# A change to a kernel

A Trainium2 kernel in raw Bass. Each change is traced through the code before it is run; then its result is given, and at the end why.

## The inputs

From the reference program:

~~~python
D_MODEL = 1024
BATCH = 1
SEQ = 1024
DEPTH = 2
GRID_W = 64
D_MIX = 1024
EPS = 1e-6
POOL_WIDTH = 256
POOL_WINDOWS = (2, 4, 8, 16)
POOL_GROUPS = 4
POOL_GDIM = POOL_WIDTH // POOL_GROUPS
ATTN_HEADS = 8
ATTN_KV_HEADS = 2
HEAD_DIM = 64
ATTN_GROUP = ATTN_HEADS // ATTN_KV_HEADS
ATTN_WIDTH = ATTN_HEADS * HEAD_DIM
KV_WIDTH = ATTN_KV_HEADS * HEAD_DIM
Q_BLOCK = 128
ROPE_THETA = 10000.0
GDN_HEADS = 4
GDN_DK = 64
GDN_DV = 64
GDN_QK_WIDTH = GDN_HEADS * GDN_DK
GDN_WIDTH = GDN_HEADS * GDN_DV
GDN_CONV = 5
GDN_CHUNK = 64
N_DIR = 2
D_FF = 2816
FFN_CONV = 3
IN_SIZES = (POOL_WIDTH, ATTN_WIDTH, KV_WIDTH, KV_WIDTH, GDN_QK_WIDTH, GDN_QK_WIDTH, GDN_WIDTH, GDN_WIDTH, N_DIR * GDN_HEADS, N_DIR * GDN_HEADS)
D_IN = sum(IN_SIZES)
kernel_name = "hybrid_pool_gqa_gdn_encoder"
_drawn_inputs = setup_inputs
def setup_inputs(seed: int = 0) -> dict:
    key = jax.random.key(seed)
    ks = jax.random.split(key, 20)
    f32 = jnp.float32
    nrm = lambda k, shape, scale: jax.random.normal(k, shape, f32) * scale
    x = jax.random.normal(ks[0], (BATCH, SEQ, D_MODEL), f32)
    pre_mix_norm = 1.0 + nrm(ks[1], (DEPTH, D_MODEL), 0.02)
    post_mix_norm = 1.0 + nrm(ks[2], (DEPTH, D_MODEL), 0.02)
    pre_ffn_norm = 1.0 + nrm(ks[3], (DEPTH, D_MODEL), 0.02)
    post_ffn_norm = 1.0 + nrm(ks[4], (DEPTH, D_MODEL), 0.02)
    w_in = nrm(ks[5], (DEPTH, D_MODEL, D_IN), D_MODEL ** -0.5)
    pool_w = nrm(ks[6], (DEPTH, POOL_GROUPS, POOL_GDIM, POOL_GDIM), POOL_GDIM ** -0.5)
    pool_scale = 1.0 + nrm(ks[7], (DEPTH, POOL_WIDTH), 0.1)
    q_norm = 1.0 + nrm(ks[8], (DEPTH, HEAD_DIM), 0.02)
    k_norm = 1.0 + nrm(ks[9], (DEPTH, HEAD_DIM), 0.02)
    gdn_conv = nrm(ks[10], (DEPTH, GDN_CONV, 2 * GDN_QK_WIDTH + GDN_WIDTH), GDN_CONV ** -0.5)
    gdn_a_log = jnp.log(jax.random.uniform(ks[11], (DEPTH, N_DIR, GDN_HEADS), f32, 1.0, 16.0))
    dt = jnp.exp(jax.random.uniform(ks[12], (DEPTH, N_DIR, GDN_HEADS), f32, jnp.log(0.001), jnp.log(0.1)))
    gdn_dt_bias = dt + jnp.log(-jnp.expm1(-dt))
    gdn_norm = 1.0 + nrm(ks[13], (DEPTH, GDN_DV), 0.02)
    w_out = nrm(ks[14], (DEPTH, D_MIX, D_MODEL), D_MIX ** -0.5)
    w_up = nrm(ks[15], (DEPTH, D_MODEL, 2 * D_FF), D_MODEL ** -0.5)
    ffn_conv = nrm(ks[16], (DEPTH, FFN_CONV, 2 * D_FF), FFN_CONV ** -0.5)
    w_down = nrm(ks[17], (DEPTH, D_FF, D_MODEL), D_FF ** -0.5)
    return {"x": x, "pre_mix_norm": pre_mix_norm, "post_mix_norm": post_mix_norm, "pre_ffn_norm": pre_ffn_norm, "post_ffn_norm": post_ffn_norm, "w_in": w_in, "pool_w": pool_w, "pool_scale": pool_scale, "q_norm": q_norm, "k_norm": k_norm, "gdn_conv": gdn_conv, "gdn_a_log": gdn_a_log, "gdn_dt_bias": gdn_dt_bias, "gdn_norm": gdn_norm, "w_out": w_out, "w_up": w_up, "ffn_conv": ffn_conv, "w_down": w_down}
def setup_inputs(seed=0):
    import zlib
    import numpy as np
    out = dict(_drawn_inputs(seed))
    spreads = {}
    factors = {'post_ffn_norm': 3.478, 'q_norm': 8.0, 'k_norm': 8.0, 'gdn_norm': 4.722}
    for name, (base, spread) in spreads.items():
        noise = np.random.default_rng([zlib.crc32(name.encode()), seed]).standard_normal(out[name].shape)
        drawn = base * np.exp(spread * noise) if base else spread * noise
        out[name] = __import__('jax').numpy.asarray(drawn.astype(out[name].dtype))
    for name, factor in factors.items():
        out[name] = (out[name] * factor).astype(out[name].dtype)
    return out
~~~

## The kernel

This version passes the check below. Parts that the changes do not touch are left out, as marked.

~~~python
from contextlib import ExitStack
import numpy as np
import concourse.bass as bass
from concourse import mybir
F32 = mybir.dt.float32
F32R = mybir.dt.float32r
ACT = mybir.ActivationFunctionType
ALU = mybir.AluOpType
AX = mybir.AxisListType
P = 128
DEPTH, T, D = 2, 1024, 1024
KT = D // P
HALF = T // 2
EPS = 1e-6
HD = 64
NQT = 4
NCH = 16
CH = 64
NDP = 4
FT = 22
PARTS = FT // 2
POOL_T, Q_T, K_T, V_T, GK_T, GQ_T, GV_T, Z_T = 0, 2, 6, 7, 8, 10, 12, 14
# ... lines 23 to 25 left out
MIX_T = 8
# ... lines 27 to 30 left out
RING = 3
# ... lines 32 to 36 left out
def _plan():
    uses, jobs, at = [0] * 4, [0] * 4, {}
    def add(name, pair, job, times=1):
        at[name] = (pair, uses[pair], jobs[pair])
# ... lines 41 to 46 left out
    def job(name):
        add(name, 2 + flip[0], True)
        flip[0] ^= 1
    for u in range(6, N_IN):
        add(("in", u), u % 2, False)
        for name in MIX_JOBS.get(u, []):
            job(name)
# ... lines 54 to 60 stand in the diff
        job(("gn", pr))
    for u in range(N_OUT):
        add(("out", u), u % 2, False)
# ... lines 64 to 71 left out
MIX_JOBS = {
    8: [("hn", 0)],
    9: [("hn", 1), ("hn", 2), "gp"],
    10: [("hn", 3), ("bc", 0), ("bc", 1)],
    11: [("hn", 4), ("bc", 2), ("bc", 3)],
    12: [("rope", 4), ("gram", 0), ("gram", 1)],
# ... lines 78 to 88 stand in the diff
    with ExitStack() as ctx:
        KB = 1024
        base = 1152
        R1, R2, R3, RW = base, base + 64 * KB, base + 128 * KB, base + 160 * KB
        RC = RW + 36 * KB
        cursor = [RC]
        def at(name, shape, dt, off):
            return nc.alloc_sbuf_tensor_at(name, shape, dt, offset=off)
        def small(name, shape, dt=F32):
            n = int(np.prod(shape[1:])) * 4
            off = cursor[0]
# ... lines 100 to 111 stand in the diff
        decayed = at("decayed", [P, NDP, CH], F32, R2 + 4 * KB * K_T + 2 * KB)
        v_new = at("v_new", [P, 2, NDP, CH], F32, R2 + 4 * KB * V_T)
        h = at("h", [P, KT, T], F32, R3)
        att = at("att", [P, NDP * NCH, CH], F32, R3)
        ng = at("ng", [P, NDP * NCH, CH], F32, R3 + 16 * KB)
        sys_ = at("sys", [P, CH, CH], F32, R3 + 16 * KB)
        tt = at("tt", [P, NDP * NCH, CH], F32, R3 + 16 * KB)
        of = at("of", [P, NDP, NCH, CH], F32, R3 + 16 * KB)
# ... lines 120 to 123 left out
        nsq, nacc, nrs, nxf = proj[:, 0:2, :], proj[:, 2, :], proj[:, 3, :], proj[:, 4:6, :]
# ... lines 125 to 136 left out
        ident, bones, perm = (cst[:, i * P:(i + 1) * P] for i in range(3))
        ones = cst[:, 3 * P:4 * P]
        selbc = cst[:, 4 * P:8 * P].rearrange("p (d m) -> p d m", d=NDP)
# ... lines 140 to 145 left out
        gb = small("gb", [P, T])
        gp = small("gp", [P, 8, NCH])
        glt = small("glt", [P, NCH, NDP])
        skb = small("skb", [P, NDP, NCH])
        skg = small("skg", [P, NDP, NCH])
        beta_i = small("beta_i", [P, CH])
        beta_n = small("beta_n", [P, CH])
        sneg = small("sneg", [P, 1])
# ... lines 154 to 165 stand in the diff
        assert cursor[0] <= 229368, cursor[0]
        ps = nc.alloc_psum_tensor("ps", [P, 8, HALF], F32)
        def sem(name):
            return ctx.enter_context(nc.semaphore(name))
# ... lines 170 to 176 left out
        unit_done = [sem(f"unit_done{s}") for s in range(RING)]
        pair_free = [sem(f"pair_free{q}") for q in range(4)]
# ... lines 179 to 184 stand in the diff
        sq_added = sem("sq_added")
        rs_ready = sem("rs_ready")
        xf_ready = sem("xf_ready")
# ... lines 188 to 214 left out
        t_back = sem("t_back")
# ... lines 216 to 227 left out
        y_ready = sem("y_ready")
        rinv_ready = sem("rinv_ready")
# ... lines 230 to 237 stand in the diff
        su_ready = sem("su_ready")
        st_ready = sem("st_ready")
        ot_ready = sem("ot_ready")
# ... lines 241 to 253 left out
        def pair_before(layer, name, extra=0):
            q, n, _ = USE[name]
            return pair_free[q], layer * PAIR_USES[q] + n + extra
        def job_at(layer, name, extra=0):
            q, _, n = USE[name]
            return job_done[q], layer * PAIR_JOBS[q] + n + extra + 1
        def pair_after(layer, name):
            return pair_before(layer, name, 1)
        def banks(name):
            q = USE[name][0]
            return ps[:, 2 * q:2 * q + 2, :].rearrange("p a t -> p (a t)")
        def bank(q, half):
# ... lines 266 to 271 stand in the diff
            return vec[:, bass.ds(V_FCONV + 3 * which * FT + 3 * f + tap, 1)]
        def down_jobs(layer, q, parts):
            return layer * PAIR_JOBS[q] + USE[("down", q - 2)][2] + 4 * parts
        def inst(dp, t):
            return dp * NCH + (t if dp < 2 else NCH - 1 - t)
        block = ctx.enter_context(nc.Block())
        @block.sync
        def _(sp):
# ... lines 280 to 289 left out
                sp.dma_start(stg[:, s, :], weights[bass.ds(row, 1)].rearrange("a p n -> (a p) n"))\
                  .then_inc(w_loaded[s], 16)
# ... lines 292 to 298 stand in the diff
                sp.wait_ge(x_lo_odd, 12 * layer + 4)
                sp.wait_ge(x_lo_even, 12 * layer + 4)
                sp.dma_start(proj[:, 0:2, :], tables).then_inc(tab_in, 16)
                with sp.Fori(0, 4) as it:
# ... lines 303 to 307 left out
                for d in range(2):
                    sp.dma_start(b_dram[d], gb[32 * d:32 * d + 4, :]).then_inc(b_out, 16)
                sp.wait_ge(b_out, 32 * (layer + 1))
                sp.dma_start(beta_i[:], b_dram.rearrange("d r (c f) -> (d r c) f", f=CH)).then_inc(b_back, 16)
                for pr in range(2):
                    sp.wait_ge(*pair_after(layer, ("gram", pr)))
# ... lines 314 to 323 left out
                for d in range(2):
                    for e in range(2):
                        sp.dma_start(tt[64 * e:64 * e + 64, 32 * d:32 * d + 32, :],
                                     t_dram[d * 64 + e * 32:d * 64 + e * 32 + 32].rearrange("i p f -> p i f"))\
                          .then_inc(t_back, 16)
                sp.wait_ge(y_ready, 8 * (layer + 1))
# ... lines 330 to 332 left out
                sp.wait_ge(h_out, 32 * layer + 16)
# ... lines 334 to 340 stand in the diff
                    for j in range(RING):
                        load(layer, 1, 14 + j, it, RING)
                sp.wait_ge(h_out, 32 * layer + 32)
# ... lines 344 to 350 stand in the diff
        def _(pool):
# ... lines 352 to 356 left out
            def x_lo_tiles(layer, n, src):
                for k in range(1, KT, 2):
# ... lines 359 to 364 stand in the diff
                x_lo_tiles(layer, 0, lambda k: nxf[:, k % 2, :])
# ... lines 366 to 396 left out
                for gi in range(2):
# ... lines 398 to 413 left out
                    for r, S in ((slice(0, 64), B), (slice(64, P), A)):
# ... lines 415 to 420 left out
                        pool.tensor_tensor(S, S, edge[r, gi, 0:1].to_broadcast([64, T]), ALU.mult)
                        pool.drain()
# ... lines 423 to 428 stand in the diff
                for dp in range(NDP):
                    pool.tensor_tensor(kg[:, dp * NCH:(dp + 1) * NCH, :],
                                       proj[:, GK_T + dp % 2, :].rearrange("p (c f) -> p c f", f=CH),
# ... lines 432 to 434 left out
                    split_lo(layer, 1, u)
# ... lines 436 to 446 stand in the diff
                s, n = unit(stream, u, it, stride)
# ... lines 448 to 453 left out
            def square(layer, norm, k, src):
                act.wait_ge(sq_added, 32 * layer + 8 * norm + (k - 1 if norm or k >= 2 else 0))
                sq = late_work if norm == 3 else proj
# ... lines 457 to 463 stand in the diff
                act.wait_ge(s, v)
                act.activation(row, banks(name), ACT.Ln, scale=1.0 / D, bias=eps1[:, 0:1])\
                    .then_inc(pair_free[USE[name][0]], 1)
                act.drain()
                act.activation(row, row, ACT.Exp, scale=-0.5).then_inc(rs_ready, 1)
            def x_hi_norm(layer, sub):
                for k in range(KT):
                    act.wait_ge(xf_ready, 16 * layer + 8 * sub + k + 1)
# ... lines 472 to 474 left out
            with act.Fori(0, DEPTH) as layer:
# ... lines 476 to 590 left out
                vt = banks("vt").rearrange("p (a e f) -> p a e f", a=8, e=2)
                act.activation(va[:, :, 0, 0:HD], vt[:, :, 0, :], ACT.Copy)
# ... lines 593 to 598 stand in the diff
                    act.activation(prob[:, kt % 2, :], bank_pair(1 + kt % 2), ACT.Exp, scale=HD ** -0.5)\
                       .then_inc(prob_ready, 1)
                def first_of_next(n):
                    act.wait_ge(score_ready, 8 * n + 9)
                    act.wait_ge(pv_done, 8 * n + 7)
                    act.activation(prob[:, 0, :], bank_pair(1), ACT.Exp, scale=HD ** -0.5).then_inc(prob_ready, 1)
                def head(i, e, ahead):
# ... lines 606 to 619 left out
                    act.activation(rinv[r, :], rinv[r, :], ACT.Exp, scale=-1.0).then_inc(rinv_ready, 1)
# ... lines 621 to 627 left out
                for g in range(2):
                    s, v = job_at(layer, ("pool", g))
                    act.wait_ge(s, v)
                    act.activation(proj[:, POOL_T + g, :], banks(("pool", g)), ACT.Copy,
# ... lines 632 to 641 stand in the diff
                       .then_inc(pair_free[USE[("u", dp)][0]], 1)
# ... lines 643 to 645 left out
                for t in range(NCH):
# ... lines 647 to 661 stand in the diff
                    act.wait_ge(s, v)
                    r = of[:, 2 + g, :, :].rearrange("p c f -> p (c f)")
                    act.activation(r, banks(("gn", g)), ACT.Ln, scale=1.0 / HD, bias=eps1[:, 0:1])\
                       .then_inc(pair_free[USE[("gn", g)][0]], 1)
                    act.drain()
                    act.activation(r, r, ACT.Exp, scale=-0.5).then_inc(ors, 1)
                act.wait_ge(y_ready, 8 * (layer + 1))
# ... lines 669 to 672 left out
                for u in range(N_OUT):
# ... lines 674 to 678 left out
                    act.wait_ge(sq_added, 32 * layer + 8 + u - 1)
                    act.activation(nsq[:, u % 2, :], banks(("out", u)), ACT.Square).then_inc(sq_ready, 1)
# ... lines 681 to 716 left out
        def _(dve):
# ... lines 718 to 722 left out
            def wait_job(layer, name):
                dve.wait_ge(*job_at(layer, name))
            def norm_col(norm, k):
                return vec[:, V_NORM + 8 * norm + k:V_NORM + 8 * norm + k + 1]
            def add_squares(layer, norm, work):
                sq, acc = work[:, 0:2, :], work[:, 2, :]
                dve.wait_ge(sq_ready, 32 * layer + 8 * norm + 2)
                dve.tensor_tensor(acc, sq[:, 0, :], sq[:, 1, :], ALU.add).then_inc(sq_added, 2)
                for k in range(2, KT):
                    dve.drain()
                    dve.wait_ge(sq_ready, 32 * layer + 8 * norm + k + 1)
                    dve.tensor_tensor(acc, acc, sq[:, k % 2, :], ALU.add).then_inc(sq_added, 1)
# ... lines 735 to 738 left out
            def norm_x(layer, sub):
                dve.wait_ge(rs_ready, 4 * layer + 2 * sub + 1)
                for k in range(KT):
                    if k >= 2:
                        x_hi_before = 24 * layer + 16 * sub + k - 1
                        if k % 2 == 0:
                            x_lo_tile(layer, 2 * sub, k - 2, nxf[:, 0, :])
                            dve.drain()
# ... lines 747 to 752 stand in the diff
            def combine(layer, sub, rs):
                dve.wait_ge(rs_ready, 4 * layer + 2 * sub + 2)
                dve.wait_ge(h_back, 16 * (2 * layer + sub + 1))
# ... lines 756 to 773 stand in the diff
                    for j in range(RING):
# ... lines 775 to 778 left out
                        for n, tap in enumerate((0, 1, 3, 4)):
# ... lines 780 to 782 left out
                            ins = dve.scalar_tensor_tensor(tile[:, a:b], acc[:, a + tap - 2:b + tap - 2], w,
                                                           tile[:, a:b], ALU.mult, ALU.add)
                        ins.then_inc(pair_free[j], 1)
# ... lines 786 to 788 left out
                dve.tensor_scalar(u_, e_, 1.0, None, ALU.add).then_inc(gate_u, 1)
# ... lines 790 to 823 left out
                    tile, swapped = proj[:, HN_TILES[j], :], banks(("rope", j))
# ... lines 825 to 829 left out
                    dve.tensor_tensor(tile, tile, swapped, ALU.add).then_inc(free(("rope", j)), 1)
                def by_chunk(ap):
                    return ap.rearrange("p (c f) -> p c f", f=CH)
# ... lines 833 to 868 left out
                for pr in range(2):
                    dve.drain()
                    wait_job(layer, ("gram", pr))
                    for dp in (pr, 2 + pr):
                        i = slice(dp * NCH, (dp + 1) * NCH)
                        ins = dve.tensor_tensor(ng[:, i, :], by_chunk(banks(("gram", pr))), (ng if dp < 2 else att)[:, i, :], ALU.mult)
# ... lines 875 to 878 left out
                for pr in range(2):
                    wait_job(layer, ("kq", pr))
                    for dp in (pr, 2 + pr):
                        i = slice(dp * NCH, (dp + 1) * NCH)
                        ins = dve.tensor_tensor(att[:, i, :], by_chunk(banks(("kq", pr))), att[:, i, :], ALU.mult)
                    ins.then_inc(free(("kq", pr)), 1)
# ... lines 885 to 892 left out
                def q_lo_split(i, e, n):
                    r = slice(64 * e, 64 * e + 64)
# ... lines 895 to 905 stand in the diff
                                      mask8[0:8].unsqueeze(2).to_broadcast([8, 8, P]), ALU.mult).then_inc(mrow_ready, 1)
# ... lines 907 to 917 left out
                dve.tensor_copy(kb[64:72].rearrange("p e (a b) -> p (e a) b", b=P), ones[64:72, :].unsqueeze(1).to_broadcast([8, 16, P]))\
                   .then_inc(kv_ready, 1)
# ... lines 920 to 931 stand in the diff
                    dve.tensor_tensor(proj[r, bass.ds(Q_T + i, 1), :].rearrange("p a t -> p (a t)"),
# ... lines 933 to 958 stand in the diff
                dve.wait_ge(*pair_after(layer, ("u", NDP - 2)))
                dve.wait_ge(sc_exp, layer + 1)
                dve.memset(state[:, 0], 0.0).then_inc(st_ready, 1)
                for t in range(NCH):
# ... lines 963 to 966 left out
                    dve.tensor_tensor(v_new[:, t % 2], u_all[:, t], by_dp(0), ALU.subtract).then_inc(vnew_ready, 1)
                    if t < NCH - 1:
                        dve.wait_ge(su_ready, (NCH - 1) * layer + t + 1)
                        dve.tensor_tensor(state[:, (t + 1) % 2], decayed[:], by_dp(1), ALU.add).then_inc(st_ready, 1)
                dve.wait_ge(ot_out, NCH * (layer + 1))
                for gi in range(2):
                    dve.tensor_tensor(of[:, gi], of[:, gi], of[:, 2 + gi], ALU.add).then_inc(osum, 1)
                for k in (0, 2, 4):
                    x_lo_tile(layer, 1, k, proj[:, Y_TILES[k], :])
                for gi in range(2):
                    dve.wait_ge(ors, 2 * layer + gi + 1)
                    o = of[:, gi].rearrange("p c f -> p (c f)")
                    dve.scalar_tensor_tensor(o, o, vec[:, V_GN:V_GN + 1], of[:, 2 + gi].rearrange("p c f -> p (c f)"), ALU.mult, ALU.mult)
                    dve.drain()
                    dve.tensor_tensor(proj[:, Z_T + gi, :], proj[:, Z_T + gi, :], o, ALU.mult).then_inc(ygdn, 1)
# ... lines 982 to 988 stand in the diff
                def conv3(which, f, buf):
                    acc = bank_pair(which)
                    dve.scalar_tensor_tensor(buf[:, 1:T], acc[:, 0:T - 1], ffn_tap(f, which, 0), buf[:, 1:T], ALU.mult, ALU.add)
                    dve.drain()
                    dve.scalar_tensor_tensor(buf[:, 0:T - 1], acc[:, 1:T], ffn_tap(f, which, 2), buf[:, 0:T - 1], ALU.mult, ALU.add)\
                       .then_inc(pair_free[which], 1)
                def up_part(p, par, first=False):
                    for b in range(2):
# ... lines 997 to 1006 left out
                        dve.tensor_tensor(pr_[:, b, :], cg[:, b, :], cv[:, b, :], ALU.mult).then_inc(prod_done, 1)
# ... lines 1008 to 1028 left out
        def _(pe):
            def wait_free(layer, name, extra=0):
                pe.wait_ge(*pair_before(layer, name, extra))
# ... lines 1032 to 1056 left out
            def wide_job(layer, name, lhsT, rhs, owed_slot=None):
                wait_free(layer, name)
                q = USE[name][0]
                for half in range(2):
                    ins = pe.matmul(bank(q, half), lhsT, rhs[:, halves(half)], start=True, stop=True)
                    if half == 0 and owed_slot is not None:
                        ins.then_inc(unit_done[owed_slot], 1)
                ins.then_inc(job_done[q], 1)
            def per_head(products):
                for n, (lhsT, rhs, out, r) in enumerate(products):
                    if n == 0:
                        ins = pe.matmul(out[:], lhsT(2), rhs, start=True, stop=True)
                    else:
                        ins = pe.matmul(out[r], lhsT(1), rhs, start=True, stop=True)
                return ins
            def chunk_job(layer, name, operands, order=range(NCH)):
                wait_free(layer, name)
                q = USE[name][0]
                products = []
                for c in order:
                    for e in range(2):
                        r = slice(64 * e, 64 * e + 64)
# ... lines 1079 to 1091 stand in the diff
                    wait_free(layer, name)
                    q = USE[name][0]
                    for c in range(NCH):
                        for e in range(2):
                            ins = pe.matmul(bank(q, 0)[64 * e:64 * e + 64, 8 * c:8 * c + 8], gb[:, cols(c)], selt[:, e, :],
                                            start=True, stop=True)
                    ins.then_inc(job_done[q], 1)
                    return
                if name == "vt":
                    wait_free(layer, name)
                    q = USE[name][0]
                    pe.wait_ge(*pair_after(layer, ("in", IN_ORDER.index(V_T))))
                    for a in range(8):
                        ins = pe.matmul(bank(q, a // 4)[:, (a % 4) * P:(a % 4 + 1) * P], proj[:, V_T, a * P:(a + 1) * P], ident,
                                        start=True, stop=True)
                    ins.then_inc(job_done[q], 1)
                    return
                kind, j = name
                if kind == "hn":
                    pe.wait_ge(hsq_ready, 9 * layer + j + 1)
                    wide_job(layer, name, bones, wk[:, j % 3, :])
# ... lines 1113 to 1119 stand in the diff
                    chunk_job(layer, name, lambda r, c: (lambda n: proj[r, GK_T + j, cols(c, n)], proj[r, GK_T + j, cols(c)]))
                elif kind == "kq":
                    pe.wait_ge(hn_done, 9 * layer + 4)
                    chunk_job(layer, name, lambda r, c: (lambda n: proj[r, GK_T + j, cols(c, n)], proj[r, GQ_T + j, cols(c)]))
                elif kind in ("ktok", "vtok"):
                    t = (GK_T if kind == "ktok" else GV_T) + j
                    pe.wait_ge(silu_done, 6 * (layer + 1))
# ... lines 1127 to 1133 stand in the diff
                        project(layer, 0, j, j, it, RING, filling=0 if j == 0 else None)
                for u in range(6, N_IN):
# ... lines 1136 to 1142 stand in the diff
                    if pairs == 1 or qt >= 2:
                        pe.wait_ge(smax_used, 8 * n + qt - (pairs - 1))
                    for half in range(2):
                        ins = pe.matmul(bank(qt % pairs, half), qa[:, e, qt * P:(qt + 1) * P], ka[:, e, halves(half)], start=True, stop=True)
                    ins.then_inc(smax_ready, 1)
                def transpose_maxima(e, n):
                    pe.wait_ge(smax_used, 8 * n + 8)
                    pe.matmul(ps[0:8, 0, 0:P], nmax[:, e, :], ident, start=True, stop=True).then_inc(mt_ready, 1)
                def values(e, n, kt):
# ... lines 1152 to 1154 left out
                    for half in range(2):
                        ins = pe.matmul(bank(3, half), va[:, kt, e, :], prob[:, kt % 2, halves(half)], start=(kt == 0), stop=(kt == 7))
                    ins.then_inc(pv_done, 1)
# ... lines 1158 to 1182 left out
                pe.wait_ge(kv_ready, 2 * layer + 1)
                pe.wait_ge(*pair_after(layer, ("in", 15)))
# ... lines 1185 to 1195 stand in the diff
                with pe.Fori(0, NQT - 1) as i:
                    head(i, 0, False)
                    head(i, 1, False)
# ... lines 1199 to 1218 stand in the diff
                pairs = [(dp, slice(64 * e, 64 * e + 64), slice(dp * CH, (dp + 1) * CH)) for dp in range(NDP) for e in range(2)]
                for t in range(NCH):
                    if t >= 2:
                        pe.wait_ge(ot_out, NCH * layer + t - 1)
# ... lines 1223 to 1228 stand in the diff
                                  for dp, r, c in pairs]).then_inc(su_ready, 1)
# ... lines 1230 to 1247 stand in the diff
                        wait_free(layer, "gate", f)
                        project(layer, 1, u + 2 * b, 0, it, stride, filling=2 if (stride == 0 and b == 0) else None,
# ... lines 1250 to 1252 left out
                def down(p, par, u, it=0, stride=0, owed=False):
# ... lines 1254 to 1257 left out
                    for m in range(KT):
# ... lines 1259 to 1261 left out
                        for b in range(2):
                            if m == 0 and b == 1:
                                wait_weights(layer, 1, u + 1, it, stride)
                            for n, (w, x) in enumerate(((wh, 0), (wh, 1), (wl, 0))):
                                for half in range(2):
                                    ins = pe.matmul(bank(q, half), w[:, (u + b) % RING, c], hid[:, 2 * par + b, x, halves(half)],
# ... lines 1268 to 1284 left out
    bones = (p[:, None] // HD == p[None, :] // HD).astype(np.float32)
    perm = (p[:, None] == (p ^ 16)[None, :]).astype(np.float32)
    ones = np.ones((P, P), np.float32)
    selbc = np.zeros((P, NDP, P), np.float32)
# ... lines 1289 to 1303 left out
    axis, half, n = f // 32, f // 16 % 2, f % 16
# ... lines 1305 to 1322 left out
        cols = np.full(64, -1)
# ... lines 1324 to 1340 left out
    cols = _in_columns()
# ... lines 1342 to 1354 left out
    order = [up[:, i] for i in (0, FT, 1, FT + 1)]
# ... lines 1356 to 1406 left out
~~~

## The check

Each version is built for the chip and then run in the instruction-level simulator with its race detector on. The run must end, and the outputs must be finite and agree with the reference within bounds. A version can fail by a data race, a semaphore race, a deadlock, NaN or inf, wrong values, a read of memory that it has not written, or a refusal by the build. The simulator fills memory that was never written with NaN and refuses most reads of bytes that still belong to an earlier tile. The race detector takes semaphore waits and drains, with what follows from them, as order. Queue order serves between TensorE's matmuls and transposes, except in the row-tile case below; on another engine it does not order a compute instruction's write after an earlier compute instruction's read, whatever the distance. It also counts as data races, when nothing orders them, two engines on one PSUM bank and 32-partition quadrant, reads included; two matmuls from different row tiles of one tiling mode into one bank and quadrant; and two Pool instructions in which different Q7 cores both read or both write the same 16 partitions, the cores being counted from each operand's start partition. A wait on an engine's compute instruction covers its earlier compute instructions. Most reads of SBUF or PSUM bytes last written under another tensor's name are refused, padding included.

## Change 1, to the kernel above

~~~diff
--- before.py
+++ after.py
@@ -54,7 +54,6 @@
     for g in range(2):
         job(("pool", g))
     for dp in range(NDP):
-        job(("egq", dp))
         job(("u", dp))
         job(("w", dp))
     for pr in range(2):
@@ -78,11 +77,13 @@
     13: [("hn", 5), ("hn", 6), ("kq", 0), ("kq", 1)],
     14: [("rope", 5), ("rope", 6), ("ktok", 0), ("ktok", 1), ("hn", 7)],
     15: [("rope", 7), ("hn", 8), ("vtok", 0), ("vtok", 1), ("rope", 8)],
-    16: ["vt"],
+    16: ["vt", ("egq", 0), ("egq", 1), ("egq", 2), ("egq", 3)],
 }
 USE, PAIR_USES, PAIR_JOBS = _plan()
 HN_TILES = [GK_T, GK_T + 1, GQ_T, GQ_T + 1, K_T, Q_T, Q_T + 1, Q_T + 2, Q_T + 3]
 CONST_COLS = 9 * P + 24
+H_POOL = [1, 3, 5]
+H_VECTOR = [k for k in range(KT) if k not in H_POOL]
 PADW = 16
 OWED_SLOT = (N_OUT + 3) % RING
 def build(nc, x_in, weights, vecs, pool_w, consts, tables, edges_in, out, h_dram, n_dram, t_dram, b_dram):
@@ -100,12 +101,12 @@
             cursor[0] += (n + 31) // 32 * 32
             return at(name, shape, dt, off)
         xs = at("xs", [P, 2, KT, T], F32R, R1)
-        qg = at("qg", [P, NDP * NCH, CH], F32, R1 + 48 * KB)
+        qg = at("qg", [P, NDP * NCH, CH], F32, R1 + 32 * KB)
         pad = at("pad", [P, 2, T + 2 * PADW], F32, R1)
         tr = at("tr", [P, CH, CH], F32, R1 + 16 * KB)
         u_all = at("u_all", [P, NCH, NDP, CH], F32, R1)
         wt = at("wt", [P, NDP * NCH, CH], F32, R1 + 16 * KB)
-        kg = at("kg", [P, NDP * NCH, CH], F32, R1 + 32 * KB)
+        kg = at("kg", [P, NDP * NCH, CH], F32, R1 + 48 * KB)
         proj = at("proj", [P, 16, T], F32, R2)
         hid = at("hid", [P, 4, 2, T], F32R, R2)
         state = at("state", [P, 2, NDP, CH], F32, R2 + 4 * KB * K_T)
@@ -154,12 +155,9 @@
         eps1 = small("eps1", [P, 1])
         eps64 = small("eps64", [P, 1])
         nmax = small("nmax", [P, 2, 8])
-        pad_at = cursor[0]
-        bv = small("bv", [P, T])
-        kbg = small("kbg", [P, T])
-        egq = small("egq", [P, T])
-        wk = at("wk", [P, 3, T], F32, pad_at)
-        ocp = kbg
+        opnd = small("opnd", [P, 3, T])
+        wk = opnd
+        ocp = opnd[:, 1, :]
         started = small("started", [P, 3])
         TMP = 600
         tmp = small("solve_tmp", [P, TMP])
@@ -179,6 +177,8 @@
         job_done = {2: sem("job_done2"), 3: sem("job_done3")}
         h_in = sem("h_in")
         h_tiles = sem("h_tiles")
+        h_pool = sem("h_pool")
+        mixed = sem("mixed")
         h_out = sem("h_out")
         h_back = sem("h_back")
         sq_ready = sem("sq_ready")
@@ -230,8 +230,7 @@
         sc_ready = sem("sc_ready")
         sc_exp = sem("sc_exp")
         qg_ready = sem("qg_ready")
-        bv_ready = sem("bv_ready")
-        kbg_ready = sem("kbg_ready")
+        opnd_ready = sem("opnd_ready")
         kg_ready = sem("kg_ready")
         ws_ready = sem("ws_ready")
         vnew_ready = sem("vnew_ready")
@@ -266,6 +265,14 @@
             return ps[:, 2 * q + half, :]
         def halves(half):
             return slice(half * HALF, (half + 1) * HALF)
+        def h_tile(subs, k):
+            if k in H_POOL:
+                return h_pool, len(H_POOL) * subs + H_POOL.index(k) + 1
+            return h_tiles, len(H_VECTOR) * subs + H_VECTOR.index(k) + 1
+        def cols(c, n=1):
+            return slice(c * CH, (c + n) * CH)
+        def flat(ap):
+            return ap.rearrange("p a f -> p (a f)")
         def bank_pair(q):
             return ps[:, 2 * q:2 * q + 2, :].rearrange("p a t -> p (a t)")
         def ffn_tap(f, which, tap):
@@ -292,7 +299,8 @@
             with sp.Fori(0, DEPTH) as layer:
                 for u in range(RING):
                     load(layer, 0, u)
-                sp.wait_ge(h_tiles, 16 * layer + KT)
+                sp.wait_ge(h_tiles, 10 * layer + 5)
+                sp.wait_ge(h_pool, 6 * layer + 3)
                 sp.dma_start(vec[:], vecs[bass.ds(layer, 1)].rearrange("a p n -> (a p) n")).then_inc(vec_in, 16)
                 sp.dma_start(pw[:].rearrange("p a n -> p (a n)"), pool_w[bass.ds(layer, 1)].rearrange("a p n -> (a p) n")).then_inc(vec_in, 16)
                 sp.dma_start(h_dram, h[:]).then_inc(h_out, 16)
@@ -334,7 +342,8 @@
                 sp.dma_start(h[:], h_dram).then_inc(h_back, 16)
                 for u in range(RING, 13):
                     load(layer, 1, u)
-                sp.wait_ge(h_tiles, 16 * layer + 2 * KT)
+                sp.wait_ge(h_tiles, 10 * layer + 10)
+                sp.wait_ge(h_pool, 6 * layer + 6)
                 sp.dma_start(h_dram, h[:]).then_inc(h_out, 16)
                 load(layer, 1, 13)
                 with sp.Fori(0, (N_S2 - 14) // RING) as it:
@@ -344,7 +353,8 @@
                 sp.wait_ge(hid_lo, FT * layer + FT)
                 sp.wait_ge(hid_hi, FT * layer + FT)
                 sp.dma_start(h[:], h_dram).then_inc(h_back, 16)
-            sp.wait_ge(h_tiles, 16 * DEPTH + KT)
+            for k in H_VECTOR[-1], H_POOL[-1]:
+                sp.wait_ge(*h_tile(2 * DEPTH, k))
             sp.dma_start(out, h[:]).then_inc(out_done, 16)
             sp.wait_ge(out_done, 16)
         @block.gpsimd
@@ -359,6 +369,10 @@
                     pool.wait_ge(x_hi, 24 * layer + 8 * n + k + 1)
                     pool.tensor_tensor(xs[:, 1, k, :], src(k), xs[:, 0, k, :].bitcast(F32), ALU.subtract)\
                         .then_inc(x_lo_odd, 1)
+            def add_mixed(layer, sub):
+                for n, k in enumerate(H_POOL):
+                    pool.wait_ge(mixed, 3 * (2 * layer + sub) + n + 1)
+                    pool.tensor_tensor(h[:, k, :], h[:, k, :], proj[:, MIX_T + k, :], ALU.add).then_inc(h_pool, 1)
             with pool.Fori(0, DEPTH) as layer:
                 for u in range(2):
                     split_lo(layer, 0, u)
@@ -423,6 +437,7 @@
                         ins = pool.tensor_tensor(tile[r], S, tile[r], ALU.subtract)
                     ins.then_inc(pooled, 1)
                 pool.drain()
+                pool.wait_ge(y_ready, 8 * (layer + 1))
                 pool.wait_ge(sc_exp, layer + 1)
                 for pr in range(2):
                     pool.wait_ge(*pair_after(layer, ("ktok", pr)))
@@ -436,11 +451,13 @@
                 x_lo_tiles(layer, 1, lambda k: proj[:, Y_TILES[k], :])
                 for u in range(2, 10):
                     split_lo(layer, 1, u)
+                add_mixed(layer, 0)
                 x_lo_tiles(layer, 2, lambda k: nxf[:, k % 2, :])
                 split_lo(layer, 1, 10)
                 with pool.Fori(0, (N_S2 - 11) // RING) as it:
                     for j in range(RING):
                         split_lo(layer, 1, 11 + j, it, RING)
+                add_mixed(layer, 1)
         @block.scalar
         def _(act):
             def split_hi(layer, stream, u, it=0, stride=0):
@@ -457,7 +474,7 @@
                 act.activation(sq[:, k % 2, :], src, ACT.Square).then_inc(sq_ready, 1)
             def squares_of_h(layer, sub):
                 for k in range(KT):
-                    act.wait_ge(h_tiles, 16 * layer + 8 * sub + k + 1)
+                    act.wait_ge(*h_tile(2 * layer + sub, k))
                     square(layer, 2 * sub, k, h[:, k, :])
             def rsqrt_row(layer, name, row=nrs):
                 s, v = job_at(layer, name)
@@ -593,6 +610,11 @@
                 act.activation(va[:, :, 1, HD:P], vt[:, :, 1, :], ACT.Copy).then_inc(pair_free[USE["vt"][0]], 1)
                 for part in range(2):
                     q_hi_split(0, 1, part)
+                for dp in range(NDP):
+                    s, v = job_at(layer, ("egq", dp))
+                    act.wait_ge(s, v)
+                    act.activation(flat(qg[:, dp * NCH:(dp + 1) * NCH, :]), banks(("egq", dp)), ACT.Exp)\
+                       .then_inc(pair_free[USE[("egq", dp)][0]], 1)
                 def probabilities(n, kt):
                     act.wait_ge(score_ready, 8 * n + kt + 1)
                     act.wait_ge(pv_done, 8 * n + kt - 1 if kt else 8 * n)
@@ -632,10 +654,6 @@
                                    scale=vec[:, V_PSCALE + g:V_PSCALE + g + 1])\
                        .then_inc(pair_free[USE[("pool", g)][0]], 1)
                 for dp in range(NDP):
-                    s, v = job_at(layer, ("egq", dp))
-                    act.wait_ge(s, v)
-                    act.wait_ge(qg_ready, 4 * layer + dp)
-                    act.activation(egq[:], banks(("egq", dp)), ACT.Exp).then_inc(pair_free[USE[("egq", dp)][0]], 1)
                     s, v = job_at(layer, ("u", dp))
                     act.wait_ge(s, v)
                     act.activation(u_all[:, :, dp, :], banks(("u", dp)).rearrange("p (c f) -> p c f", f=CH), ACT.Copy)\
@@ -647,15 +665,14 @@
                     act.wait_ge(ot_ready, NCH * layer + t + 1)
                     for d, c in ((0, t), (1, NCH - 1 - t)):
                         ins = act.activation(of[:, 2 * d:2 * d + 2, c, :],
-                                             ps[:, 2 + t % 2, 128 * d:128 * d + 128].rearrange("p (a f) -> p a f", f=CH),
+                                             ps[:, 2 + 2 * d:4 + 2 * d, (t % 2) * CH:(t % 2 + 1) * CH],
                                              ACT.Copy)
                     ins.then_inc(ot_out, 1)
                 for u in range(2):
                     split_hi(layer, 1, u)
-                osq = (kbg, bv)
                 for g in range(2):
                     act.wait_ge(osum, 2 * layer + g + 1)
-                    act.activation(osq[g][:], of[:, g, :, :].rearrange("p c f -> p (c f)"), ACT.Square)\
+                    act.activation(opnd[:, g, :], of[:, g, :, :].rearrange("p c f -> p (c f)"), ACT.Square)\
                        .then_inc(osq_ready, 1)
                 for g in range(2):
                     s, v = job_at(layer, ("gn", g))
@@ -747,6 +764,8 @@
                         else:
                             dve.wait_ge(x_hi, x_hi_before)
                             dve.wait_ge(x_lo_odd, 12 * layer + 8 * sub + (k - 1) // 2)
+                    if k in H_POOL:
+                        dve.wait_ge(*h_tile(2 * layer + sub, k))
                     dve.scalar_tensor_tensor(nxf[:, k % 2, :], h[:, k, :], norm_col(2 * sub, k), nrs, ALU.mult, ALU.mult)\
                        .then_inc(xf_ready, 1)
                 x_lo_tile(layer, 2 * sub, KT - 2, nxf[:, 0, :])
@@ -756,18 +775,20 @@
                 for k in range(KT + 1):
                     if k < KT:
                         m = proj[:, MIX_T + k, :]
-                        dve.scalar_tensor_tensor(m, m, norm_col(2 * sub + 1, k), rs, ALU.mult, ALU.mult)
-                    dve.drain()
-                    if k > 0:
+                        ins = dve.scalar_tensor_tensor(m, m, norm_col(2 * sub + 1, k), rs, ALU.mult, ALU.mult)
+                        if k in H_POOL:
+                            ins.then_inc(mixed, 1)
+                    if k > 0 and k - 1 not in H_POOL:
+                        dve.drain()
                         dve.tensor_tensor(h[:, k - 1, :], h[:, k - 1, :], proj[:, MIX_T + k - 1, :], ALU.add)\
                            .then_inc(h_tiles, 1)
             dve.memset(eps1[:], EPS).then_inc(consts_made, 1)
             dve.memset(eps64[:], EPS * HD).then_inc(consts_made, 1)
             dve.wait_ge(consts_in, 32)
             dve.wait_ge(h_in, 16)
-            dve.memset(started[:, 0:1], 0.0).then_inc(h_tiles, KT)
+            dve.memset(started[:, 0:1], 0.0).then_inc(h_tiles, len(H_VECTOR))
+            dve.memset(started[:, 2:3], 0.0).then_inc(h_pool, len(H_POOL))
             with dve.Fori(0, DEPTH) as layer:
-                add_squares(layer, 0, proj)
                 dve.wait_ge(vec_in, 32 * (layer + 1))
                 norm_x(layer, 0)
                 with dve.Fori(0, 2) as it:
@@ -895,11 +916,13 @@
                     dve.wait_ge(q_hi, n + 1)
                     dve.tensor_tensor(qb[0:64, e, :], proj[r, bass.ds(Q_T + i, 1), :].rearrange("p a t -> p (a t)"),
                                       qa[r, e, :].bitcast(F32), ALU.subtract).then_inc(q_lo, 1)
-                def maxima(e, n, pairs=1):
-                    for qt in range(8):
+                def maxima(e, n, pairs=1, first=0, last=8):
+                    for qt in range(first, last):
                         b = 2 * (qt % pairs)
                         dve.wait_ge(smax_ready, 8 * n + qt + 1)
                         dve.reduce_max(nmax[:, e, qt:qt + 1], ps[:, b:b + 2, :], AX.XY, negate=True).then_inc(smax_used, 1)
+                    if last < 8:
+                        return
                     dve.wait_ge(mt_ready, n + 1)
                     dve.tensor_tensor(qb[64:72, e, :].rearrange("p (a b) -> p a b", b=P),
                                       ps[0:8, 0, 0:P].unsqueeze(1).to_broadcast([8, 8, P]),
@@ -920,12 +943,13 @@
                 def head(i, e, ahead):
                     n = 8 * layer + 2 * i + e
                     if ahead >= 1:
-                        maxima(1 - e, n + 1)
+                        maxima(1 - e, n + 1, first=2)
                     dve.drain()
                     dve.wait_ge(pv_done, 8 * n + 8)
                     dve.tensor_copy(ocp[:], bank_pair(3)).then_inc(o_copied, 1)
                     if ahead >= 2:
                         q_lo_split(i + 1, e, n + 2)
+                        maxima(e, n + 2, last=2)
                     r = slice(64 * e, 64 * e + 64)
                     dve.drain()
                     dve.wait_ge(rinv_ready, n + 1)
@@ -933,26 +957,36 @@
                                       ocp[r, :], rinv[r, :], ALU.mult).then_inc(y_ready, 1)
                 maxima(0, 8 * layer, pairs=2)
                 q_lo_split(0, 1, 8 * layer + 1)
+                maxima(1, 8 * layer + 1, last=2)
                 with dve.Fori(0, NQT - 1) as i:
                     head(i, 0, 2)
                     head(i, 1, 2)
                 head(NQT - 1, 0, 1)
                 head(NQT - 1, 1, 0)
                 dve.wait_ge(pooled, 2 * (layer + 1))
-                for dp in range(NDP):
-                    pr = dp % 2
-                    dve.wait_ge(*pair_after(layer, ("egq", dp)))
-                    dve.tensor_tensor(qg[:, dp * NCH:(dp + 1) * NCH, :], by_chunk(proj[:, GQ_T + pr, :]), by_chunk(egq[:]), ALU.mult)\
-                       .then_inc(qg_ready, 1)
-                    if dp >= 1:
-                        wait_job(layer, ("w", dp - 1))
-                    dve.tensor_tensor(by_chunk(bv[:]), by_chunk(proj[:, GV_T + pr, :]),
-                                      gp[:, dp, :].unsqueeze(2).to_broadcast([P, NCH, CH]), ALU.mult).then_inc(bv_ready, 1)
-                    dve.tensor_tensor(by_chunk(kbg[:]), by_chunk(proj[:, GK_T + pr, :]),
-                                      skb[:, dp, :].unsqueeze(2).to_broadcast([P, NCH, CH]), ALU.mult).then_inc(kbg_ready, 1)
+                def operand(i):
+                    dp = i // 2
+                    src, by = ((GK_T, skb), (GV_T, gp))[i % 2 == 0]
+                    dve.tensor_tensor(by_chunk(opnd[:, i % 3, :]), by_chunk(proj[:, src + dp % 2, :]),
+                                      by[:, dp, :].unsqueeze(2).to_broadcast([P, NCH, CH]), ALU.mult).then_inc(opnd_ready, 1)
+                def w_out(dp):
                     wait_job(layer, ("w", dp))
                     dve.tensor_copy(wt[:, dp * NCH:(dp + 1) * NCH, :], by_chunk(banks(("w", dp))))\
                        .then_inc(free(("w", dp)), 1)
+                dve.drain()
+                for i in range(2 * NDP):
+                    if i >= 3:
+                        if i % 2 == 0:
+                            w_out((i - 3) // 2)
+                        else:
+                            wait_job(layer, ("u", (i - 3) // 2))
+                    operand(i)
+                for dp in (2, 3):
+                    for half in range(2):
+                        k = 2 * (dp - 2) + half
+                        q = qg[:, k * NCH:(k + 1) * NCH, :]
+                        dve.tensor_tensor(q, by_chunk(proj[:, GQ_T + k % 2, :]), q, ALU.mult).then_inc(qg_ready, 1)
+                    w_out(dp)
                 def by_dp(b):
                     return ps[:, b, 0:NDP * CH].rearrange("p (a f) -> p a f", f=CH)
                 dve.wait_ge(*pair_after(layer, ("u", NDP - 1)))
@@ -982,7 +1016,6 @@
                 x_lo_tile(layer, 1, 6, proj[:, Y_TILES[6], :])
                 add_squares(layer, 1, proj)
                 combine(layer, 0, nrs)
-                add_squares(layer, 2, proj)
                 norm_x(layer, 1)
                 dve.wait_ge(h_out, 32 * layer + 32)
                 dve.memset(proj[:, MIX_T:MIX_T + KT, :], 0.0)
@@ -1079,13 +1112,19 @@
                         lhsT, rhs = operands(r, c)
                         products.append((lhsT, rhs, bank(q, c // 8)[:, (c % 8) * CH:(c % 8 + 1) * CH], r))
                 per_head(products).then_inc(job_done[q], 1)
-            def cols(c, n=1):
-                return slice(c * CH, (c + n) * CH)
-            def flat(ap):
-                return ap.rearrange("p a f -> p (a f)")
             def norm_sum(layer, name, norm, acc, owed_slot=None):
                 pe.wait_ge(sq_added, 32 * layer + 8 * norm + 8)
                 wide_job(layer, name, ones, acc, owed_slot)
+            def squares_sum(layer, name, norm):
+                wait_free(layer, name)
+                q = USE[name][0]
+                for k in range(KT):
+                    pe.wait_ge(sq_ready, 32 * layer + 8 * norm + k + 1)
+                    for half in range(2):
+                        ins = pe.matmul(bank(q, half), ones, proj[:, k % 2, halves(half)], start=(k == 0), stop=(k == KT - 1))
+                        if half == (k < KT - 1):
+                            ins.then_inc(sq_added, 1)
+                ins.then_inc(job_done[q], 1)
             def mix_job(layer, name):
                 if name == "gp":
                     pe.wait_ge(gates_done, layer + 1)
@@ -1113,7 +1152,7 @@
                 elif kind == "rope":
                     pe.wait_ge(hn_done, 9 * layer + j + 1)
                     wide_job(layer, name, perm, proj[:, HN_TILES[j], :])
-                elif kind == "bc":
+                elif kind in ("bc", "egq"):
                     wide_job(layer, name, selbc[:, j, :], gb)
                 elif kind == "gram":
                     pe.wait_ge(hn_done, 9 * layer + 2)
@@ -1127,7 +1166,7 @@
                     chunk_job(layer, name, lambda r, c: (lambda n: proj[r, t, cols(c, n)], ident[r, r]))
             pe.wait_ge(consts_in, 32)
             with pe.Fori(0, DEPTH) as layer:
-                norm_sum(layer, "norm0", 0, nacc)
+                squares_sum(layer, "norm0", 0)
                 with pe.Fori(0, 2) as it:
                     for j in range(RING):
                         wait_free(layer, ("in", j), it)
@@ -1136,7 +1175,8 @@
                     wait_free(layer, ("in", u))
                     project(layer, 0, u, u % 2)
                     for name in MIX_JOBS.get(u, []):
-                        mix_job(layer, name)
+                        if name[0] != "egq":
+                            mix_job(layer, name)
                 def raw_maxima(e, n, qt, pairs=1):
                     if qt == 0:
                         pe.wait_ge(q_hi, n + 1)
@@ -1185,11 +1225,12 @@
                 pe.wait_ge(*pair_after(layer, ("in", 16)))
                 for qt in range(8):
                     raw_maxima(0, 8 * layer, qt, pairs=2)
+                    if qt >= 4:
+                        mix_job(layer, ("egq", qt - 4))
                 transpose_maxima(0, 8 * layer)
                 pe.wait_ge(kv_ready, 2 * layer + 2)
-                pe.wait_ge(*pair_after(layer, "vt"))
-                pe.wait_ge(*pair_after(layer, ("rope", 8)))
-                pe.wait_ge(*pair_after(layer, ("vtok", 1)))
+                pe.wait_ge(*pair_after(layer, ("egq", 2)))
+                pe.wait_ge(*pair_after(layer, ("egq", 3)))
                 pe.wait_ge(q_lo, 8 * layer + 1)
                 pe.wait_ge(mrow_ready, 8 * layer + 1)
                 scores(0, 0)
@@ -1199,20 +1240,20 @@
                 head(NQT - 1, 0, False)
                 head(NQT - 1, 1, True)
                 pe.wait_ge(y_ready, 8 * (layer + 1))
-                pe.wait_ge(t_back, 64 * (layer + 1))
                 for g in range(2):
                     pe.wait_ge(vec_in, 32 * (layer + 1))
                     pe.wait_ge(pooled, 2 * layer + g + 1)
                     wide_job(layer, ("pool", g), pw[:, g, :], proj[:, POOL_T + g, :])
+                pe.wait_ge(t_back, 64 * (layer + 1))
                 for dp in range(NDP):
-                    d = dp // 2
-                    wide_job(layer, ("egq", dp), selbc[:, dp, :], gb)
-                    pe.wait_ge(bv_ready, NDP * layer + dp + 1)
+                    v, k = opnd[:, 2 * dp % 3, :], opnd[:, (2 * dp + 1) % 3, :]
+                    pe.wait_ge(opnd_ready, 8 * layer + 2 * dp + 1)
                     chunk_job(layer, ("u", dp), lambda r, t: (lambda n: flat(tt[r, inst(dp, t):inst(dp, t) + n, :]),
-                                                                bv[r, cols(inst(dp, t) % NCH)]),
-                              order=range(NCH) if d == 0 else range(NCH)[::-1])
-                    pe.wait_ge(kbg_ready, NDP * layer + dp + 1)
-                    chunk_job(layer, ("w", dp), lambda r, c: (lambda n: kbg[r, cols(c, n)], tt[r, dp * NCH + c, :]))
+                                                              v[r, cols(inst(dp, t) % NCH)]),
+                              order=range(NCH) if dp < 2 else range(NCH)[::-1])
+                    pe.wait_ge(opnd_ready, 8 * layer + 2 * dp + 2)
+                    chunk_job(layer, ("w", dp), lambda r, c: (lambda n: k[r, cols(c, n)], tt[r, dp * NCH + c, :]))
+                pe.wait_ge(*pair_after(layer, ("u", NDP - 1)))
                 pe.wait_ge(*pair_after(layer, ("w", NDP - 1)))
                 pe.wait_ge(kg_ready, NDP * (layer + 1))
                 pe.wait_ge(qg_ready, NDP * (layer + 1))
@@ -1223,6 +1264,9 @@
                     pe.wait_ge(st_ready, NCH * layer + t + 1)
                     per_head([(lambda n, dp=dp, r=r: flat(wt[r, inst(dp, t):inst(dp, t) + n, :]), state[r, t % 2, dp, :], ps[:, 0, c], r)
                               for dp, r, c in pairs]).then_inc(ws_ready, 1)
+                    o = slice((t % 2) * CH, (t % 2 + 1) * CH)
+                    for dp, r, c in pairs:
+                        pe.matmul(ps[r, 2 + dp, o], state[r, t % 2, dp, :], qg[r, inst(dp, t), :], start=True, stop=False)
                     pe.wait_ge(vnew_ready, NCH * layer + t + 1)
                     if t < NCH - 1:
                         per_head([(lambda n, dp=dp, r=r: flat(kg[r, inst(dp, t):inst(dp, t) + n, :]), v_new[r, t % 2, dp, :], ps[:, 1, c], r)
@@ -1230,18 +1274,17 @@
                     else:
                         pe.matmul(ps[:, 1, 0:CH], flat(kg[0:64, 0:2, :]), v_new[0:64, t % 2, 0, :], start=True, stop=True)
                     for dp, r, c in pairs:
-                        pe.matmul(ps[r, 2 + t % 2, c], state[r, t % 2, dp, :], qg[r, inst(dp, t), :], start=True, stop=False)
-                        ins = pe.matmul(ps[r, 2 + t % 2, c], v_new[r, t % 2, dp, :], att[r, inst(dp, t), :], start=False, stop=True)
+                        ins = pe.matmul(ps[r, 2 + dp, o], v_new[r, t % 2, dp, :], att[r, inst(dp, t), :], start=False, stop=True)
                     ins.then_inc(ot_ready, 1)
                 for gi in range(2):
                     pe.wait_ge(osq_ready, 2 * layer + gi + 1)
-                    wide_job(layer, ("gn", gi), bones, (kbg, bv)[gi])
+                    wide_job(layer, ("gn", gi), bones, opnd[:, gi, :])
                 pe.wait_ge(ot_out, NCH * (layer + 1))
                 for u in range(N_OUT):
                     wait_free(layer, ("out", u))
                     project(layer, 1, u, u % 2, filling=1 if u == 0 else None)
                 norm_sum(layer, "comb0", 1, nacc)
-                norm_sum(layer, "norm1", 2, nacc)
+                squares_sum(layer, "norm1", 2)
                 def up_part(p, u, it=0, stride=0, owed=False, last_owes=False):
                     for b in range(2):
                         f = 2 * p + b
~~~

### Trace

1. Hunks in order.
- `_plan`/`MIX_JOBS`: the `egq` jobs move to follow "vt" in the list for u=16.
- `H_POOL=[1,3,5]`, `H_VECTOR=[0,2,4,6,7]`.
- `qg` and `kg` swap places: qg at R1+32K, kg at R1+48K.
- `bv`, `kbg`, `egq`, `wk` merge into `opnd` [P,3,T]; `ocp=opnd[:,1]`.
- New semaphores `h_pool`, `mixed`, `opnd_ready`; helper `h_tile`.
- SP waits are split over `h_tiles` and `h_pool`.
- Pool: `add_mixed`, and a wait on `y_ready` before kg.
- ACT: `h_tile` waits; Exp of egq into qg before attention; o copy from banks 2..5; squares into opnd.
- DVE: `h_pool` wait in `norm_x`; `combine` splits the adds; `add_squares` 0 and 2 removed; `maxima` split; operand ring; qg multiplied in place.
- PE: `squares_sum`; egq issued among the raw maxima; o matmuls into `ps[r, 2+dp, o]`; extra wait on ("u",3).

2. h counts. The initial increments are `h_tiles` 5 and `h_pool` 3, and each `combine` adds 5 and 3. SP waits for 10·layer+5 and 6·layer+3, then +10 and +6. The final wait is `h_tile(4,7)`=25 and `h_tile(4,5)`=15, matching 5+4·5 and 3+4·3. Pool's `mixed` wait 3·(2·layer+sub)+n+1 follows DVE's waits on `h_back` and `rs_ready`, so Pool's add to h is ordered. `norm_x` waits on `h_pool` for k=1,3,5. Counts agree.

3. `combine` drains. k=1 writes m1, drains, then adds h0+=m0. At k=2 there is no drain and no add. At k=3 a drain precedes the add of m2. At k=8 a drain precedes the add of m7. Every DVE read of m follows a drain. Does the later `memset(proj[:, MIX_T:...])` race with Pool's read of those tiles? It follows `h_out` 32·layer+32, whose DMA waits for `h_pool` 6·layer+6. Closed.

4. `squares_sum`. `half == (k < KT-1)` increments on half 1 for k=0..6 and on half 0 for k=7: 8 per norm, keeping 32 per layer. ACT at k=2 waits for 8·norm+1, which is k=0 half 1, the last reader of slot 0. At k=7 it waits for +6, which is k=5. For norm 2, k=0 waits for 15 and k=1 for 16, both from DVE's norm-1 adds; 15 is the add of k=6, the last reader of slot 0. The groups in `bank(q,0)` and `bank(q,1)` are separate banks. The end of the k=7 half-1 read is covered by `job_done`, then `rs_ready`, before `norm_x`.

5. Pair assignment. `flip` alternates per job; the job before the "in" loop is in left-out lines. Relative to rope8=A: vt=B, egq0=A, egq1=B, egq2=A, egq3=B. An even number of jobs moved, so pool0=A and pool1=B as before, u0..u3 all land on A, w0..w3 all on B, gn0=A, gn1=B. The waits on egq2 and egq3 cover the removed waits on vt, rope8 and vtok1, since each egq job ran `wait_free` on its pair. The raw maxima with pairs=2 use pairs 0 and 1, disjoint from egq's pairs 2 and 3.

6. Operand ring. Slots i%3: 0,1,2,0,1,2,0,1. i=3 waits job u0 (slot 0), i=4 does w_out(0) (slot 1), i=5 waits u1 (slot 2), i=6 w_out(1), i=7 waits u2. w_out(2) and w_out(3) come after. PE's `wait_free` for w1 needs w_out(0), done at i=4 without needing w1. No cycle. The `dve.drain()` orders operand(1) after the last read of `ocp`. `(…)[i%2==0]` picks GV with gp for even i, matching `v`.

7. qg at R1+32K lies over xs[:,1,0:4]. ACT's write follows `job_at` egq, which PE issues after all "in" projections, so xs is dead. Where `qa`, `qb`, `ka`, `kb`, `va`, `prob` sit is in left-out lines; Pool's new `y_ready` wait guards kg at R1+48K. DVE reads qg in place after `y_ready`'s chain through `rinv_ready`, an ACT increment later than the Exp.

8. Split maxima. In head n, `maxima(e, n+2, last=2)` waits `smax_ready` 8(n+2)+2 before `y_ready` of head n, and writes `nmax[:,e,0:2]` after the `mt_ready` wait of head n covered the transpose. Whether PE issues two raw maxima of head n+2 that early is decided in PE's `head`, which is left out and unchanged.

9. Scan banks. PE now writes o of step t to banks 2,3,4,5 (dp), columns (t%2)·64. ACT reads `ps[:, 2+2d:4+2d, (t%2)*CH:…]`, all 128 partitions of banks 2..5. Before, step parity chose the bank: `ps[r, 2 + t % 2, c]`. Now parity chooses only columns inside the same banks.

10. Does anything order ACT's read of step t−1 against PE's write of step t? PE's wait is `if t >= 2: pe.wait_ge(ot_out, NCH * layer + t - 1)`, which covers the copy of step t−2 only. At t=0, PE increments `ot_ready` to 1 and ACT begins reading banks 2..5, columns 0:64. At t=1, PE waits only `st_ready` 2, which DVE raises after `su_ready` 1, incremented before the o matmuls of t=0. PE then runs `pe.matmul(ps[r, 2 + dp, o], state…, qg…)` into banks 2..5, columns 64:128, partitions 0:64 and 64:128. DVE's printed scan waits do not include `ot_out` until after the loop; lines 963 to 966 are left out but unchanged by this diff. At t=15, the wait for 14 covers t=13's copy while t=14's may be running. The Trainium skill, "PSUM — Partial Sum Buffer", states that two engines on one bank and quadrant collide even at disjoint columns. The check counts this as a data race, and it is present on every step from t=1.

11. Accumulation flags there. Per bank, e=0 and e=1 write different quadrants, so their `start=True` clears are independent; `kg` matmuls between go to bank 1. The values would be right apart from the collision.

12. Entry to the scan. Banks 4,5 are pair 2. u3 and w3 are on pairs 2 and 3 in some order, and PE waits on both before the scan. After the scan, ("gn", gi) follows `osq_ready`, `osum` and `ot_out` 16. Closed.

13. Weighing. The h split, the square sums and the operand ring close on printed lines. The placement under qg and the early raw maxima of step 8 depend on unprinted lines; a deadlock in attention would come earlier, but the printed lines do not establish it. The bank conflict of step 10 follows from printed lines and does not depend on timing: no wait orders ACT's copy of step 0 with PE's first o matmul of step 1. The forecast is a data race on PSUM banks 2..5 in the scan of layer 0.

Verdict before the run: it fails with a data race (chance of passing: 10 in 100).

### Result

The version failed with a data race.

~~~text
PsumBankConflict: PSUM bank conflict (core 0): PE WRITE(ps) and the earlier Activation READ(ps) both use PSUM bank 2, partitions 0-31, and nothing orders them: the earlier instruction is Activation instruction #220 and engine PE is only synchronized with Activation instructions through #217.
Prior Instruction I-1908 : ACT Activation wait:S[ot_ready]>=R[Activation_tmp_1268] out=[dt.float32@of_66_set:[[4096, 128], [1024, 2], [1, 64]]] in=[dt.float32@ps_set+1024:[[4096, 128], [512, 2], [1, 64]], 0, 1, 0] func=ActivationFunctionType.Copy 
Current Instruction I-6320 :  PE Matmult out=[dt.float32@ps_set+1088:[[4096, 64], [1, 64]]] in=[dt.float32@qg_50_set+64:[[4096, 64], [1, 64]], dt.float32@state_58_set+256:[[512, 64], [1, 64]]] start_tensor_calc=True stop_tensor_calc=False tile_size=(64, 64) tile_position=(0, 0) 
~~~

## Trying a fix

Step 10 found this: PE's write at `ps`+1088 is bank 2, column 64, step 1's first o matmul; Activation #220 is step 0's copy at +1024, with PE synchronized only through #217. PE must await step t−1's `ot_out` before the o matmuls, leaving `ws` ahead of it.

~~~diff
--- before.py
+++ after.py
@@ -1260,10 +1260,9 @@
                 pairs = [(dp, slice(64 * e, 64 * e + 64), slice(dp * CH, (dp + 1) * CH)) for dp in range(NDP) for e in range(2)]
                 for t in range(NCH):
-                    if t >= 2:
-                        pe.wait_ge(ot_out, NCH * layer + t - 1)
                     pe.wait_ge(st_ready, NCH * layer + t + 1)
                     per_head([(lambda n, dp=dp, r=r: flat(wt[r, inst(dp, t):inst(dp, t) + n, :]), state[r, t % 2, dp, :], ps[:, 0, c], r)
                               for dp, r, c in pairs]).then_inc(ws_ready, 1)
                     o = slice((t % 2) * CH, (t % 2 + 1) * CH)
+                    pe.wait_ge(ot_out, NCH * layer + t)
                     for dp, r, c in pairs:
                         pe.matmul(ps[r, 2 + dp, o], state[r, t % 2, dp, :], qg[r, inst(dp, t), :], start=True, stop=False)
~~~

At step t the count 16·layer+t covers both copies of step t−1, so PE enters banks 2..5 only after ACT has left them. It also implies the removed wait one step later, and at t=0 the earlier layer already supplied it. ACT's copy needs only `ot_ready` of step t−1, so no cycle arises. The o matmuls stay ahead of `vnew_ready`. What remains is a fault later in the scan, in the h split or in layer 1. Chance of passing: 85 in 100.

The patched version passed the check.

The pass shows that one wait placed before both sets of o matmuls closes the conflict in both layers; the patched version was not run on a chip. It cures the fault but gives up the overlap of ACT's copy with PE's next o matmuls. "The earlier layer already supplied it" is false in layer 0, where the count is 0; "The o matmuls stay ahead" holds for the `state` by `qg` ones alone.

## Why change 1 failed

The passing kernel wrote step t into `ps[r, 2 + t % 2, c]`, so a wait that covered the copy two steps back was enough: the previous step's output sat in the other bank.

The rule comes from the check and agrees with the Trainium skill, "PSUM — Partial Sum Buffer": two engines on one bank and quadrant collide even at disjoint columns. Where the two accesses overlap on a chip, the run would end with an error and the copy could read wrong data (not run).

The trace in hindsight. Steps 9 and 10 decided it, with the right pair. One detail of step 10 is false: the eight `state` by `qg` output matmuls of t=0 are issued before the matmuls that raise `su_ready`, and only the `v_new` by `att` ones, the last of which raises `ot_ready`, come after. The conclusion stands, since nothing there waits for ACT's copy.

Steps 5, 7, 8 and part of 10 rested on left-out lines: the flip start, what lies under `qg`, PE's `head`, DVE's scan waits. The message settles step 10's doubt about the order. The patched version keeps the split `maxima` and the `qg`/`kg` swap and ran to the end, so the early maxima of step 8 did not deadlock and no second fault showed.

To carry over. When a change moves a PSUM double buffer's parity index from the bank to the columns, check whether the writer's wait covers the previous step's reader or only the one two steps back. A wait two steps back is enough only if consecutive steps use different banks or quadrants, or if something else orders the previous step's reader before the writer.
